# Hybrid attention and mLSTM transformer block with squared-ReLU feed-forward

A Trainium2 kernel in Tile, and a series of changes to it. Each change is traced through the code, then its result is given.

The kernel runs one block over 256 tokens of width 2048: attention with rotary tables, an mLSTM with convolved queries and keys, gated branch mixing, a residual and a squared-ReLU feed-forward. A list of `steps` pairs weight sources with a matmul part and a post part. Except at the one step with three sources, the main loop loads and splits the weights of step i into `whi` and `wlo` tiles, then runs the matmuls and the post of step i - 1. Activations are kept as a high and a low plane, in `xw` before the mix and in `hw` after it, and `hw` takes the single slot of `xw`. Dependencies between tiles order the engines, slots per tag bound how far work runs ahead, and `keep_in_program_order` pins selected instructions.

## The inputs

The reference program's inputs, by name, type and shape:

~~~text
x: float32 [1, 256, 2048]
positions: int32 [1, 256]
norm_mix_pre: float32 [1, 2048]
w_in: float32 [1, 2048, 11272]
conv_w: float32 [1, 4, 2048]
conv_b: float32 [1, 2048]
i_bias: float32 [1, 4]
f_bias: float32 [1, 4]
mlstm_norm: float32 [1, 1024]
w_branch_m: float32 [1, 1024, 2048]
w_branch_a: float32 [1, 1024, 2048]
w_out: float32 [1, 2048, 2048]
norm_mix_post: float32 [1, 2048]
norm_ffn_pre: float32 [1, 2048]
w_up: float32 [1, 2048, 8192]
w_down: float32 [1, 8192, 2048]
norm_ffn_post: float32 [1, 2048]
~~~

## The kernel

This version passes the check below.

~~~python
from contextlib import ExitStack
import concourse.bass as bass
import concourse.tile as tile
from concourse import mybir
from concourse._compat import with_exitstack
from concourse.masks import make_identity
F32 = mybir.dt.float32
F32R = mybir.dt.float32r
I32 = mybir.dt.int32
AF = mybir.ActivationFunctionType
ALU = mybir.AluOpType
AX = mybir.AxisListType
PSUM = bass.MemoryType.PSUM
P = 128
T = 256
D = 2048
KT = D // P
MH, MD = 4, 256
AH, AD = 8, 128
MW = MH * MD
AW = AH * AD
DFF = 4 * D
GW = (AW + 2 * MH) // 3
FCH = 1024
NCH = DFF // FCH
EPS = 1e-6
BIG = 3.0e38
S_POST, S_FFN, S_MN, S_CW, S_CB, S_BIAS, S_IF, S_N = 0, 16, 32, 40, 104, 120, 128, 129
INV_FREQ = (
    1.0, 0.86596435, 0.7498942, 0.64938164, 0.56234133, 0.48696753, 0.4216965, 0.36517414,
    0.31622776, 0.27384198, 0.23713736, 0.2053525, 0.17782794, 0.15399265, 0.13335215, 0.1154782,
    0.1, 0.08659643, 0.074989416, 0.064938165, 0.05623413, 0.048696753, 0.04216965, 0.03651741,
    0.03162278, 0.027384195, 0.023713736, 0.020535251, 0.017782794, 0.015399265, 0.013335215,
    0.01154782, 0.01, 0.008659643, 0.0074989423, 0.0064938166, 0.0056234132, 0.0048696753,
    0.004216965, 0.0036517414, 0.0031622779, 0.0027384197, 0.0023713738, 0.002053525,
    0.0017782794, 0.0015399265, 0.0013335214, 0.001154782, 0.001, 0.00086596434, 0.0007498942,
    0.00064938166, 0.0005623413, 0.0004869675, 0.0004216965, 0.0003651741, 0.0003162278,
    0.00027384196, 0.00023713738, 0.0002053525, 0.00017782794, 0.00015399265, 0.00013335215,
    0.00011547819,
)
TWO_PI = (6.28125, 0.0019350051879882812, 3.019813448190689e-07, 1.0253376273028358e-11)
INV_2PI = 0.15915494309189535
PI = 3.14159265358979
RND = 1.5 * 2.0 ** 23
def _order():
    o = [("av", g, u) for g in range(3) for u in range(4)]
    for h in range(AH):
        o += [("q", h), ("k", h)]
        if h % 2:
            o.append(("mv", 0, h // 2))
    light = [("mv", 1, u) for u in range(4)] + [("mo", c) for c in range(8)]
    light += [("gm", 0), ("ga", 0), ("gm", 1), ("ga", 1)]
    for h in range(MH):
        for j, n in enumerate(("mq", "mq", "mk", "mk")):
            o += [(n, 2 * h + j % 2), light[4 * h + j]]
    o += [("gm", 2), ("ga", 2), ("gm", 3), ("ga", 3)]
    for c in range(KT):
        o.append(("br", c))
        if c + 4 < KT:
            o += [("gm", c + 4), ("ga", c + 4)]
    return o
@with_exitstack
def tile_hybrid_block(ctx, tc, xT, pos, pre, small, wa, wi, wo, wu, wd, wpost, out):
    nc = tc.nc
    V, S, G, PE = nc.vector, nc.scalar, nc.gpsimd, nc.tensor
    const = ctx.enter_context(tc.tile_pool(name="const", bufs=1))
    wp = ctx.enter_context(tc.tile_pool(name="wp", bufs=1))
    tmp = ctx.enter_context(tc.tile_pool(name="tmp", bufs=2))
    tiny = ctx.enter_context(tc.tile_pool(name="tiny", bufs=4))
    pa = ctx.enter_context(tc.tile_pool(name="pa", bufs=1))
    pb = ctx.enter_context(ExitStack())
    pt = pb.enter_context(tc.tile_pool(name="pt", bufs=1))
    pacc = ctx.enter_context(tc.tile_pool(name="pacc", bufs=5, space=PSUM))
    psm = ctx.enter_context(tc.tile_pool(name="psm", bufs=3, space=PSUM))
    def t256():
        return tmp.tile([P, T], F32, name="t256", tag="t256", bufs=6)
    def acc_tile():
        return pacc.tile([P, 512], F32, name="acc", tag="acc")
    def sm_tile():
        return psm.tile([P, 512], F32, name="sm", tag="sm")
    ident = const.tile([P, P], F32, name="ident")
    ones = const.tile([P, P], F32, name="ones")
    amask = const.tile([P, 384], F32, name="amask")
    mmask = const.tile([P, 384], F32, name="mmask")
    pre_in = const.tile([P, KT], F32, name="pre_in")
    sm_in = const.tile([P, S_N], F32, name="sm_in")
    x = const.tile([P, KT, T], F32, name="x")
    rcol = const.tile([P, 2], F32, name="rcol")
    rbc = const.tile([P, T], F32, name="rbc")
    cosr = pt.tile([P, T], F32, name="cosr")
    sinr = pt.tile([P, T], F32, name="sinr")
    xw = pa.tile([P, KT, 2, T], F32R, name="xw", tag="xw")
    ha = pa.tile([P, AH, 2, T], F32R, name="ha", tag="ha")
    hm = pa.tile([P, 8, 2, T], F32R, name="hm", tag="hm")
    V.memset(ones, 1.0)
    make_identity(nc, ident)
    G.memset(amask, BIG)
    G.memset(mmask, -BIG)
    for c in (0, 2):
        cs = slice(c * P, (c + 1) * P)
        G.affine_select(out=amask[:, cs], in_=amask[:, cs], pattern=[[-1, P]],
                        compare_op=ALU.is_ge, fill=-BIG, base=0, channel_multiplier=1)
        G.affine_select(out=mmask[:, cs], in_=mmask[:, cs], pattern=[[1, P]],
                        compare_op=ALU.is_ge, fill=BIG, base=0, channel_multiplier=-1)
    def keep_warm(n):
        ps = sm_tile()
        for _ in range(n):
            tc.keep_in_program_order(
                PE.matmul(out=ps[:, 0:P], lhsT=ones, rhs=ones, start=True, stop=True))
    def raw_tile():
        return wp.tile([P, 2048], F32, name="raw", tag="raw", bufs=3)
    def load(src):
        raw = raw_tile()
        nc.sync.dma_start(out=raw[:, 0:src.shape[1]], in_=src)
        return raw
    def split(raw, pool=None, half=1024, pieces=1, between=None):
        parts = []
        for h in range(2):
            if pool is None:
                hi = wp.tile([P, 1024], F32R, name="whi", tag="whi", bufs=4)
                lo = wp.tile([P, 1024], F32R, name="wlo", tag="wlo", bufs=4)
            else:
                hi = pool.tile([P, 1024], F32R, name="ehi", tag="ehi", bufs=2)
                lo = pool.tile([P, 1024], F32R, name="elo", tag="elo", bufs=2)
            n = half // pieces
            for i in range(pieces):
                if between:
                    between(h * pieces + i)
                s = slice(i * n, (i + 1) * n)
                r = raw[:, h * half + i * n:h * half + (i + 1) * n]
                S.copy(out=hi[:, s], in_=r)
                V.tensor_tensor(out=lo[:, s], in0=r, in1=hi[:, s].bitcast(F32), op=ALU.subtract)
            parts.append((hi, lo))
        return parts
    def wk(parts, k, n):
        per = 1024 // n
        hi, lo = parts[k // per]
        s = slice((k % per) * n, (k % per + 1) * n)
        return hi[:, s], lo[:, s]
    def mm_feat(accs, units, mov, k0=0, nk=KT, after_k=None):
        for k in range(nk):
            m = mov(k)
            for acc, parts in zip(accs, units):
                hi, lo = wk(parts, k0 + k, P)
                PE.matmul(out=acc[:, 0:2 * T], lhsT=hi, rhs=m, start=k == 0, stop=False)
                PE.matmul(out=acc[:, 0:T], lhsT=lo, rhs=m[:, 0, :], start=False, stop=k == nk - 1)
            if after_k:
                after_k(k)
    def mm_tok(accs, parts, mov, kbase, start, stop, halves=(0, 1), n=512):
        for k, h in [(k, h) for k in range(4) for h in halves]:
            hi, lo = wk(parts, k, n)
            m = mov(kbase + k)
            ts = slice(h * P, (h + 1) * P)
            acc = accs[h][:, 0:n]
            PE.matmul(out=acc, lhsT=m[:, 0, ts], rhs=hi, start=start and k == 0, stop=False)
            PE.matmul(out=acc, lhsT=m[:, 1, ts], rhs=hi, start=False, stop=False)
            PE.matmul(out=acc, lhsT=m[:, 0, ts], rhs=lo, start=False, stop=stop and k == 3)
    def mm_feat_one(acc, parts, mov):
        for k in range(KT):
            m = mov(k)
            hi, lo = wk(parts, k, P)
            PE.matmul(out=acc[:, 0:T], lhsT=hi, rhs=m[:, 0, :], start=k == 0, stop=False)
            PE.matmul(out=acc[:, 0:T], lhsT=hi, rhs=m[:, 1, :], start=False, stop=False)
            PE.matmul(out=acc[:, 0:T], lhsT=lo, rhs=m[:, 0, :], start=False, stop=k == KT - 1)
    def both(acc):
        b = t256()
        S.copy(out=b, in_=acc[:, T:2 * T])
        s = t256()
        V.tensor_tensor(out=s, in0=acc[:, 0:T], in1=b, op=ALU.add)
        return s
    def split_act(dst, src, scale):
        S.activation(out=dst[:, 0, :], in_=src, func=AF.Copy, scale=scale)
        V.scalar_tensor_tensor(out=dst[:, 1, :], in0=src, scalar=scale,
                               in1=dst[:, 0, :].bitcast(F32), op0=ALU.mult, op1=ALU.subtract)
    def newton(dst, y, v, n):
        a = tiny.tile([P, n], F32, name="rs_a", tag="rs_a")
        V.scalar_tensor_tensor(out=a, in0=y, scalar=-0.5, in1=y, op0=ALU.mult, op1=ALU.mult)
        V.tensor_tensor(out=a, in0=a, in1=v, op=ALU.mult)
        V.scalar_tensor_tensor(out=dst, in0=a, scalar=1.5, in1=y, op0=ALU.add, op1=ALU.mult)
    def rsqrt(dst, v, n):
        i = tiny.tile([P, n], I32, name="rs_i", tag="rs_i")
        y = tiny.tile([P, n], F32, name="rs_y", tag="rs_y")
        V.tensor_single_scalar(out=i, in_=v.bitcast(I32), scalar=1, op=ALU.logical_shift_right)
        V.tensor_scalar(out=y.bitcast(I32), in0=i, scalar1=-1.0, scalar2=float(0x5F3759DF),
                        op0=ALU.mult, op1=ALU.add)
        for it in range(3):
            newton(dst if it == 2 else y, y, v, n)
    def rsqrt_act(dst, v, n, between=None):
        y = tiny.tile([P, n], F32, name="rs_y", tag="rs_y")
        S.activation(out=y, in_=v, func=AF.Sqrt)
        if between:
            between()
        V.reciprocal(out=y, in_=y)
        newton(dst, y, v, n)
    def col_stats(col, sq, root):
        ps = sm_tile()
        for h in range(2):
            for i, q in enumerate(sq):
                tc.keep_in_program_order(
                    PE.matmul(out=ps[:, 2 * h:2 * h + 2], lhsT=q[:, h * P:(h + 1) * P],
                              rhs=ones[:, 0:2], start=i == 0, stop=i == len(sq) - 1))
        v = tiny.tile([P, 2], F32, name="cs_v", tag="cs_v")
        V.tensor_scalar(out=v, in0=ps[:, 0:4].rearrange("p (h t) -> p h t", t=2)[:, :, 0],
                        scalar1=1.0 / D, scalar2=EPS, op0=ALU.mult, op1=ALU.add)
        root(col, v, 2)
    def bc_row(dst, col):
        ps = sm_tile()
        for h in range(2):
            PE.matmul(out=ps[:, h * P:(h + 1) * P], lhsT=col[:, h:h + 1].to_broadcast([P, P]),
                      rhs=ident, start=True, stop=True)
        S.copy(out=dst, in_=ps[:, 0:T])
    sq = tmp.tile([P, T], F32, name="sq", tag="sq", bufs=1)
    def add_square(k, src):
        if k == 0:
            S.activation(out=sq, in_=src, func=AF.Square)
        else:
            q = t256()
            S.activation(out=q, in_=src, func=AF.Square)
            V.tensor_tensor(out=sq, in0=sq, in1=q, op=ALU.add)
    def x_stats(n):
        for k in range(4 * n, 4 * n + 4):
            add_square(k, x[:, k])
        if n == 3:
            col_stats(rcol, [sq], rsqrt)
            bc_row(rbc, rcol)
    def rope_tables():
        p_i = tmp.tile([P, T], I32, name="p_i", tag="t256", bufs=6)
        nc.sync.dma_start(out=p_i, in_=pos.partition_broadcast(P))
        ang, k, kh, kl = t256(), t256(), t256(), t256()
        V.tensor_copy(out=ang, in_=p_i)
        V.tensor_scalar(out=ang, in0=ang, scalar1=sm_in[:, S_IF:S_IF + 1], scalar2=None,
                        op0=ALU.mult)
        V.tensor_scalar(out=k, in0=ang, scalar1=INV_2PI, scalar2=RND, op0=ALU.mult, op1=ALU.add)
        V.tensor_scalar(out=k, in0=k, scalar1=-RND, scalar2=None, op0=ALU.add)
        V.tensor_scalar(out=kh, in0=k, scalar1=RND * 4096, scalar2=-RND * 4096, op0=ALU.add,
                        op1=ALU.add)
        V.tensor_tensor(out=kl, in0=k, in1=kh, op=ALU.subtract)
        for c in TWO_PI:
            V.scalar_tensor_tensor(out=ang, in0=kh, scalar=-c, in1=ang, op0=ALU.mult, op1=ALU.add)
            V.scalar_tensor_tensor(out=ang, in0=kl, scalar=-c, in1=ang, op0=ALU.mult, op1=ALU.add)
        for dst, sh in ((sinr, 0.0), (cosr, PI / 2)):
            a, w = k, kh
            V.tensor_scalar(out=a, in0=ang, scalar1=sh, scalar2=None, op0=ALU.add)
            V.tensor_scalar(out=w, in0=a, scalar1=PI, scalar2=-2 * PI, op0=ALU.is_gt, op1=ALU.mult)
            V.tensor_tensor(out=a, in0=a, in1=w, op=ALU.add)
            V.tensor_scalar(out=a, in0=a, scalar1=-PI, scalar2=PI, op0=ALU.max, op1=ALU.min)
            S.activation(out=dst, in_=a, func=AF.Sin)
            V.tensor_tensor(out=dst, in0=dst, in1=rbc, op=ALU.mult)
        V.tensor_scalar(out=sinr[64:128], in0=sinr[64:128], scalar1=-1.0, scalar2=None,
                        op0=ALU.mult)
    av = pt.tile([P, 2, AW], F32, name="av", tag="t8k", bufs=1)
    mv = pt.tile([P, 2, MH, MD + 2], F32, name="mv", tag="mv", bufs=1)
    V.memset(mv[:, :, :, MD:MD + 2], 1.0)
    def t384(name):
        return pt.tile([P, 384], F32, name=name, tag="t384", bufs=4)
    def rope(acc):
        s = both(acc)
        o = pt.tile([P, T], F32, name="qka", tag="qka", bufs=4)
        r = t256()
        V.tensor_tensor(out=r[0:64], in0=s[64:128], in1=sinr[64:128], op=ALU.mult)
        V.tensor_tensor(out=r[64:128], in0=s[0:64], in1=sinr[0:64], op=ALU.mult)
        V.tensor_tensor(out=o, in0=s, in1=cosr, op=ALU.mult)
        V.tensor_tensor(out=o, in0=o, in1=r, op=ALU.add)
        return o
    def attend(h, q, k):
        ps = sm_tile()
        PE.matmul(out=ps[:, 0:P], lhsT=q[:, 0:P], rhs=k[:, 0:P], start=True, stop=True)
        PE.matmul(out=ps[:, P:3 * P], lhsT=q[:, P:T], rhs=k, start=True, stop=True)
        s = t384("att_s")
        V.tensor_tensor(out=s, in0=ps[:, 0:384], in1=amask, op=ALU.min)
        m = tiny.tile([P, 2], F32, name="att_m", tag="att_m")
        V.reduce_max(out=m[:, 0:1], in_=s[:, 0:P], axis=AX.X)
        V.reduce_max(out=m[:, 1:2], in_=s[:, P:3 * P], axis=AX.X)
        scale = float(AD) ** -0.5
        V.tensor_scalar(out=m, in0=m, scalar1=-scale, scalar2=None, op0=ALU.mult)
        p = t384("att_p")
        z = tiny.tile([P, 2], F32, name="att_z", tag="att_z")
        S.activation(out=p[:, 0:P], in_=s[:, 0:P], func=AF.Exp, bias=m[:, 0:1], scale=scale,
                     accum_out=z[:, 0:1])
        S.activation(out=p[:, P:384], in_=s[:, P:384], func=AF.Exp, bias=m[:, 1:2], scale=scale,
                     accum_out=z[:, 1:2])
        V.reciprocal(out=z, in_=z)
        S.activation(out=p[:, 0:P], in_=p[:, 0:P], func=AF.Copy, scale=z[:, 0:1])
        S.activation(out=p[:, P:384], in_=p[:, P:384], func=AF.Copy, scale=z[:, 1:2])
        pp = sm_tile()
        for b in range(3):
            PE.transpose(out=pp[:, b * P:(b + 1) * P], in_=p[:, b * P:(b + 1) * P], identity=ident)
        pT = t384("att_pT")
        S.copy(out=pT, in_=pp[:, 0:384])
        po = sm_tile()
        cs = slice(h * AD, (h + 1) * AD)
        PE.matmul(out=po[:, 0:T], lhsT=av[:, 0, cs], rhs=pT[:, 0:T], start=True, stop=False)
        PE.matmul(out=po[:, P:T], lhsT=av[:, 1, cs], rhs=pT[:, T:384], start=False, stop=True)
        S.copy(out=ha[:, h, 0, :], in_=po[:, 0:T])
        V.tensor_tensor(out=ha[:, h, 1, :], in0=po[:, 0:T], in1=ha[:, h, 0, :].bitcast(F32),
                        op=ALU.subtract)
    gr = pt.tile([4, 512], F32, name="gr")
    rows = pt.tile([4, 384], F32, name="rows")
    gtmp = pt.tile([4, 512], F32, name="gtmp")
    rc = pt.tile([P, 4, 4], F32, name="rc")
    so = {}
    def gates(pg):
        g = pt.tile([P, 2, 8], F32, name="g")
        for h in range(2):
            V.scalar_tensor_tensor(out=g[:, h, :], in0=pg[h][:, GW - 8:GW], scalar=rcol[:, h:h + 1],
                                   in1=sm_in[:, S_BIAS:S_BIAS + 8], op0=ALU.mult, op1=ALU.add)
        pr = sm_tile()
        for j in range(2):
            for h in range(2):
                PE.matmul(out=pr[0:4, (2 * j + h) * P:(2 * j + h + 1) * P],
                          lhsT=g[:, h, 4 * j:4 * j + 4], rhs=ident, start=True, stop=True)
        V.tensor_copy(out=gr, in_=pr[0:4, :])
        li, f = gr[:, 0:T], gr[:, T:2 * T]
        a, b = gtmp[:, 0:T], gtmp[:, T:2 * T]
        S.activation(out=a, in_=f, func=AF.Abs)
        S.activation(out=a, in_=a, func=AF.Exp, scale=-1.0)
        S.activation(out=a, in_=a, func=AF.Ln, bias=1.0)
        V.scalar_tensor_tensor(out=f, in0=f, scalar=0.0, in1=a, op0=ALU.min, op1=ALU.subtract)
        for h in range(2):
            hs = slice(h * P, (h + 1) * P)
            V.tensor_tensor_scan(out=b[:, hs], data0=ones[0:4, :], data1=f[:, hs], initial=0.0,
                                 op0=ALU.mult, op1=ALU.add)
        V.tensor_tensor(out=li, in0=li, in1=b, op=ALU.subtract)
        m0, m1 = rows[:, 0:P], rows[:, 2 * P:3 * P]
        V.tensor_tensor_scan(out=m0, data0=li[:, 0:P], data1=li[:, 0:P], initial=0.0,
                             op0=ALU.max, op1=ALU.max)
        mp = pt.tile([4, 1], F32, name="mp")
        V.tensor_tensor(out=mp, in0=b[:, P - 1:P], in1=m0[:, P - 1:P], op=ALU.add)
        V.tensor_tensor_scan(out=m1, data0=li[:, P:T], data1=li[:, P:T], initial=mp,
                             op0=ALU.max, op1=ALU.max)
        V.tensor_scalar(out=rows[:, P:2 * P], in0=m1, scalar1=b[:, P - 1:P], scalar2=None,
                        op0=ALU.subtract)
        V.tensor_tensor(out=f[:, 0:P], in0=b[:, 0:P], in1=m0, op=ALU.add)
        V.tensor_tensor(out=f[:, P:T], in0=b[:, P:T], in1=m1, op=ALU.add)
        pc = sm_tile()
        for j in range(4):
            PE.matmul(out=pc[:, 4 * j:4 * j + 4], lhsT=gr[:, j * P:(j + 1) * P],
                      rhs=ident[0:4, 0:4], start=True, stop=True)
        V.tensor_copy(out=rc[:, 0:2].rearrange("p a b -> p (a b)"), in_=pc[:, 0:8])
        S.activation(out=rc[:, 2:4].rearrange("p a b -> p (a b)"), in_=pc[:, 8:16], func=AF.Exp,
                     scale=-1.0)
    def conv(cb, dst, acc):
        s = both(acc)
        m = pt.tile([P, T + 4], F32, name="cv_m", tag="cv_m", bufs=2)
        V.memset(m[:, 0:4], 0.0)
        V.tensor_tensor(out=m[:, 4:], in0=s, in1=rbc, op=ALU.mult)
        o = t256()
        w = sm_in[:, S_CW + 4 * cb:S_CW + 4 * cb + 4]
        S.activation(out=o, in_=m[:, 1:T + 1], func=AF.Identity, scale=w[:, 0:1],
                     bias=sm_in[:, S_CB + cb:S_CB + cb + 1])
        for j in range(1, 4):
            V.scalar_tensor_tensor(out=o, in0=m[:, 1 + j:T + 1 + j], scalar=w[:, j:j + 1], in1=o,
                                   op0=ALU.mult, op1=ALU.add)
        t = t256()
        S.activation(out=t, in_=o, func=AF.Tanh, scale=0.5)
        V.scalar_tensor_tensor(out=dst, in0=t, scalar=1.0, in1=o, op0=ALU.add, op1=ALU.mult)
    def mo_post(c, acc):
        if c == 0:
            so["t"] = pt.tile([P, 8, T], F32, name="sig_o", tag="t8k", bufs=1)
        s = both(acc)
        V.tensor_tensor(out=s, in0=s, in1=rbc, op=ALU.mult)
        S.activation(out=so["t"][:, c], in_=s, func=AF.Tanh, scale=0.5)
    def mlstm(h, qk):
        pbc = sm_tile()
        PE.matmul(out=pbc[:, 0:384], lhsT=ident[0:4, h:h + 1].to_broadcast([4, P]), rhs=rows,
                  start=True, stop=True)
        e = t384("ml_e")
        V.scalar_tensor_tensor(out=e[:, 0:T], in0=pbc[:, 0:T], scalar=rc[:, 0, h:h + 1],
                               in1=mmask[:, 0:T], op0=ALU.subtract, op1=ALU.max)
        V.scalar_tensor_tensor(out=e[:, T:384], in0=pbc[:, T:384], scalar=rc[:, 1, h:h + 1],
                               in1=mmask[:, T:384], op0=ALU.subtract, op1=ALU.max)
        S.activation(out=e, in_=e, func=AF.Exp, scale=-1.0)
        ps = sm_tile()
        for d in range(2):
            PE.matmul(out=ps[:, 0:T], lhsT=qk[:, 2 + d, 0:P], rhs=qk[:, d, :], start=d == 0,
                      stop=d == 1)
        for d in range(2):
            PE.matmul(out=ps[:, T:384], lhsT=qk[:, 2 + d, P:T], rhs=qk[:, d, P:T], start=d == 0,
                      stop=d == 1)
        s = t384("ml_s")
        V.scalar_tensor_tensor(out=s, in0=ps[:, 0:384], scalar=0.25 * MD ** -0.5, in1=e,
                               op0=ALU.mult, op1=ALU.mult)
        hn = pt.tile([P, 2, MD + 2], F32, name="hn", tag="hn", bufs=2)
        p0 = sm_tile()
        PE.matmul(out=p0[:, 0:MD + 2], lhsT=s[:, 0:P], rhs=mv[:, 0, h, :], start=True, stop=True)
        S.copy(out=hn[:, 0], in_=p0[:, 0:MD + 2])
        p1 = sm_tile()
        PE.matmul(out=p1[:, 0:MD + 2], lhsT=s[:, P:T], rhs=mv[:, 0, h, :], start=True, stop=False)
        PE.matmul(out=p1[:, 0:MD + 2], lhsT=s[:, T:384], rhs=mv[:, 1, h, :], start=False, stop=True)
        S.copy(out=hn[:, 1], in_=p1[:, 0:MD + 2])
        den = hn[:, :, MD]
        d = tiny.tile([P, 2], F32, name="ml_d", tag="ml_d")
        V.scalar_tensor_tensor(out=d, in0=den, scalar=-1.0, in1=den, op0=ALU.mult, op1=ALU.max)
        V.tensor_tensor(out=d, in0=d, in1=rc[:, 2:4, h], op=ALU.max)
        V.reciprocal(out=d, in_=d)
        v = tiny.tile([P, 2], F32, name="ml_v", tag="ml_v")
        for t in range(2):
            j = t256()
            S.activation(out=j, in_=hn[:, t, 0:MD], func=AF.Square, scale=d[:, t:t + 1],
                         accum_out=v[:, t:t + 1])
        V.tensor_scalar(out=v, in0=v, scalar1=1.0 / MD, scalar2=EPS, op0=ALU.mult, op1=ALU.add)
        r = tiny.tile([P, 2], F32, name="ml_r", tag="ml_r")
        rsqrt(r, v, 2)
        V.tensor_tensor(out=r, in0=r, in1=d, op=ALU.mult)
        for t in range(2):
            S.activation(out=hn[:, t, 0:MD], in_=hn[:, t, 0:MD], func=AF.Copy,
                         scale=r[:, t:t + 1])
        return hn
    def mlstm_out(h, hn):
        for vt in range(2):
            c = 2 * h + vt
            pT = sm_tile()
            for t in range(2):
                PE.transpose(out=pT[:, t * P:(t + 1) * P], in_=hn[:, t, vt * P:(vt + 1) * P],
                             identity=ident)
            y, z = t256(), t256()
            S.activation(out=y, in_=pT[:, 0:T], func=AF.Copy,
                         scale=sm_in[:, S_MN + c:S_MN + c + 1])
            V.scalar_tensor_tensor(out=z, in0=so["t"][:, c], scalar=1.0, in1=y, op0=ALU.add,
                                   op1=ALU.mult)
            split_act(hm[:, c], z, 0.5)
    steps = []
    def feat_step(src, mov, post, after_k=None):
        st = {}
        def mm(units):
            st["a"] = [acc_tile() for _ in units]
            mm_feat(st["a"], units, mov, after_k=after_k)
        steps.append((src if isinstance(src, list) else [src], mm, lambda: post(*st["a"])))
    def xmov(k):
        return xw[:, k]
    tok_acc = {}
    def tok_step(src, name, grp, u, evac, n=512):
        def mm(units):
            if u == 0:
                tok_acc[name] = [acc_tile(), acc_tile()]
            mm_tok(tok_acc[name], units[0], xmov, 4 * u, u == 0, u == 3, n=n)
        def post():
            if u == 3:
                for h in range(2):
                    evac(grp, h, tok_acc[name][h])
        steps.append(([src], mm, post))
    def av_evac(grp, h, acc):
        n = min(GW, AW - grp * GW)
        S.activation(out=av[:, h, grp * GW:grp * GW + n], in_=acc[:, 0:n], func=AF.Copy,
                     scale=rcol[:, h:h + 1])
        if grp == 2:
            pg.append(acc)
    def mv_evac(grp, h, acc):
        for j in range(2):
            S.activation(out=mv[:, h, 2 * grp + j, 0:MD], in_=acc[:, j * MD:(j + 1) * MD],
                         func=AF.Copy, scale=rcol[:, h:h + 1])
    gt = {}
    mg = {}
    pool = {}
    pg = []
    first_av = []
    qka = {}
    qkm = {}
    heads = {}
    def gate_post(name, acc):
        s = both(acc)
        V.tensor_tensor(out=s, in0=s, in1=rbc, op=ALU.mult)
        g = pa.tile([P, T], F32, name="gt", tag="gt", bufs=8)
        S.activation(out=g, in_=s, func=AF.Tanh, scale=0.5)
        gt[name] = g
    def branch_step(src, c):
        st = {}
        def mm(units):
            st["a"], st["m"] = acc_tile(), acc_tile()
            mm_feat([st["a"]], units, lambda k: ha[:, k], k0=0, nk=8)
            mm_feat([st["m"]], units, lambda k: hm[:, k], k0=8, nk=8)
        def post():
            if c == 0:
                pb.close()
                pool["mg"] = pb.enter_context(tc.tile_pool(name="pmg", bufs=1))
            y = []
            for n in "am":
                s = both(st[n])
                V.scalar_tensor_tensor(out=s, in0=gt.pop(("g" + n, c)), scalar=1.0, in1=s,
                                       op0=ALU.add, op1=ALU.mult)
                y.append(s)
            V.tensor_tensor(out=y[0], in0=y[0], in1=y[1], op=ALU.add)
            if c % 2 == 0:
                mg[c // 2] = pool["mg"].tile([P, 2, 2, T], F32R, name=f"mg{c // 2}")
            split_act(mg[c // 2][:, c % 2], y[0], 0.5)
        steps.append(([src], mm, post))
    def conv_post(n, c, acc):
        h, j = c // 2, c % 2 + (2 if n == "mk" else 0)
        if j == 0:
            qkm[h] = pt.tile([P, 4, T], F32, name="qkm", tag="qkm", bufs=2)
        conv(c + (8 if n == "mk" else 0), qkm[h][:, j], acc)
        if j == 3:
            heads[h] = mlstm(h, qkm.pop(h))
    def rope_post(n, h, acc):
        qka[n] = rope(acc)
        if n == "k":
            attend(h, qka.pop("q"), qka.pop("k"))
    def then(f, *args):
        src, mm, post = steps[-1]
        def both_posts():
            post()
            f(*args)
        steps[-1] = (src, mm, both_posts)
    for i, (n, *a) in enumerate(_order()):
        if n == "av":
            evac = av_evac if a[0] == 2 else (lambda g, h, acc: first_av.append((g, h, acc)))
            tok_step(wa[i], n, a[0], a[1], evac, n=GW)
            if 2 < 4 * a[0] + a[1] < 7:
                then(x_stats, 4 * a[0] + a[1] - 3)
            if a == [1, 3]:
                then(lambda: [av_evac(*f) for f in first_av])
            if a == [2, 0]:
                then(rope_tables)
            if a == [2, 3]:
                then(lambda: gates(pg))
        elif n == "mv":
            tok_step(wi[i - 12], n, a[0], a[1], mv_evac)
        elif n in ("q", "k"):
            feat_step(wi[i - 12], xmov, lambda acc, n=n, h=a[0]: rope_post(n, h, acc))
        elif n == "mo":
            feat_step(wi[i - 12], xmov, lambda acc, c=a[0]: mo_post(c, acc))
        elif n in ("mq", "mk"):
            feat_step(wi[i - 12], xmov, lambda acc, n=n, c=a[0]: conv_post(n, c, acc))
        elif n in ("gm", "ga"):
            feat_step(wi[i - 12], xmov, lambda acc, n=n, c=a[0]: gate_post((n, c), acc))
        else:
            branch_step(wi[i - 12], a[0])
        done = {("mo", 1): 0, ("mo", 5): 1, ("ga", 0): 2, ("ga", 2): 3}.get((n, *a))
        if done is not None:
            then(lambda h=done: mlstm_out(h, heads.pop(h)))
    late = {}
    def mgmov(k):
        return mg[k // 2][:, k % 2]
    def mix_post(c, acc):
        if c == 0:
            late["mixw"] = pa.tile([P, KT, T], F32, name="mixw", tag="ha")
        s = both(acc)
        S.activation(out=late["mixw"][:, c], in_=s, func=AF.Copy,
                     scale=sm_in[:, S_POST + c:S_POST + c + 1])
        add_square(c, s)
        if c == 0:
            S.activation(out=tiny.tile([P, 2], F32, name="warm", tag="warm"), in_=sq[:, 0:2],
                         func=AF.Sqrt)
    def last_mix():
        acc, c = late["acc"], KT - 1
        q = t256()
        S.activation(out=q, in_=acc[:, 0:T], func=AF.Square)
        S.activation(out=late["mixw"][:, c], in_=acc[:, 0:T], func=AF.Copy,
                     scale=sm_in[:, S_POST + c:S_POST + c + 1])
        keep_warm(3)
        col_stats(rcol, [sq, q], rsqrt_act)
        keep_warm(6)
        bc_row(rbc, rcol)
        keep_warm(6)
    def residual():
        mixw = late["mixw"]
        hw = late["hw"] = pa.tile([P, KT, 2, T], F32R, name="hw", tag="xw")
        pin = tc.keep_in_program_order
        for k in range(KT + 3):
            if k < KT:
                pin(V.tensor_tensor(out=mixw[:, k], in0=mixw[:, k], in1=rbc, op=ALU.mult))
            if 0 < k <= KT:
                j = k - 1
                pin(V.tensor_tensor(out=x[:, j], in0=x[:, j], in1=mixw[:, j], op=ALU.add))
                S.activation(out=hw[:, j, 0], in_=x[:, j], func=AF.Copy,
                             scale=sm_in[:, S_FFN + j:S_FFN + j + 1])
                late["sq", j] = t256()
                S.activation(out=late["sq", j], in_=x[:, j], func=AF.Square)
            if k > 2:
                j = k - 3
                pin(V.scalar_tensor_tensor(
                    out=hw[:, j, 1], in0=x[:, j], scalar=sm_in[:, S_FFN + j:S_FFN + j + 1],
                    in1=hw[:, j, 0].bitcast(F32), op0=ALU.mult, op1=ALU.subtract))
    for c in range(KT - 1):
        feat_step(wo[c], mgmov, lambda acc, c=c: mix_post(c, acc))
    def mm_last(units):
        late["acc"] = acc_tile()
        mm_feat_one(late["acc"], units[0], mgmov)
    steps.append(([wo[KT - 1]], mm_last, last_mix))
    def open_mlp():
        pb.close()
        pool["f"] = pb.enter_context(tc.tile_pool(name="pf", bufs=1))
        x1 = late["x1"] = pa.tile([P, 2, D], F32, name="x1", tag="ha")
        late["y"] = pa.tile([P, 2, D], F32, name="y", tag="hm")
        late["wp"] = pool["f"].tile([P, D], F32, name="wp_bc")
        nc.sync.dma_start(out=late["wp"], in_=wpost.partition_broadcast(P))
        late["ssq"] = pool["f"].tile([P, 2, 4], F32, name="ssq")
        for k0 in range(0, KT, 4):
            for h in range(2):
                ps = sm_tile()
                for j in range(4):
                    PE.transpose(out=ps[:, j * P:(j + 1) * P], in_=x[:, k0 + j, h * P:(h + 1) * P],
                                 identity=ident)
                S.copy(out=x1[:, h, k0 * P:(k0 + 4) * P], in_=ps)
    ut = {}
    def up_post(j, i, acc):
        s = both(acc)
        V.tensor_tensor(out=s, in0=s, in1=rbc, op=ALU.mult)
        r = t256()
        V.scalar_tensor_tensor(out=r, in0=s, scalar=0.0, in1=s, op0=ALU.max, op1=ALU.mult)
        if i % 4 == 0:
            ut[j, i // 4] = pool["f"].tile([P, 4, 2, T], F32R, name="ut", tag="ut", bufs=4)
        split_act(ut[j, i // 4][:, i % 4], r, 1.0)
    def x1_squares(k):
        if k == 0:
            late["ss"] = [sm_tile(), sm_tile()]
        q = late.pop(("sq", k))
        for h in range(2):
            PE.matmul(out=late["ss"][h][:, 0:2], lhsT=q[:, h * P:(h + 1) * P], rhs=ones[:, 0:2],
                      start=k == 0, stop=k == KT - 1)
    def first_up(*accs):
        v = tiny.tile([P, 2], F32, name="cs_v", tag="cs_v")
        for h in range(2):
            V.tensor_scalar(out=v[:, h:h + 1], in0=late["ss"][h][:, 0:1], scalar1=1.0 / D,
                            scalar2=EPS, op0=ALU.mult, op1=ALU.add)
        rsqrt_act(rcol, v, 2)
        bc_row(rbc, rcol)
        open_mlp()
        for i, acc in enumerate(accs):
            up_post(0, i, acc)
    def hmov(k):
        return late["hw"][:, k]
    def down_step(j, e, v):
        def mm(units):
            if v == 0:
                tok_acc["d"] = [acc_tile(), acc_tile()]
            mm_tok(tok_acc["d"], units[0], umov(j), 4 * v, v == 0, v == 1)
        def post():
            if v == 0:
                return
            y = late["y"]
            es = slice(e * 512, (e + 1) * 512)
            for h in range(2):
                if j == 0:
                    S.copy(out=y[:, h, es], in_=tok_acc["d"][h])
                elif j < NCH - 1:
                    V.tensor_tensor(out=y[:, h, es], in0=tok_acc["d"][h], in1=y[:, h, es],
                                    op=ALU.add)
                else:
                    last_sum(h, e, tok_acc["d"][h])
                    last_scale(h, e)
        steps.append(([wd[8 * j + 2 * e + v]], mm, post))
    def umov(j):
        return lambda k: ut[j, k // 4][:, k % 4]
    def last_sum(h, e, acc):
        y = late["y"][:, h, e * 512:(e + 1) * 512]
        add = V.tensor_tensor(out=y, in0=acc, in1=y, op=ALU.add)
        q = pool["f"].tile([P, 512], F32, name="q512", tag="q512", bufs=1)
        S.activation(out=q, in_=y, func=AF.Square, accum_out=late["ssq"][:, h, e:e + 1])
        return add
    def last_scale(h, e):
        es = slice(e * 512, (e + 1) * 512)
        y = late["y"][:, h, es]
        V.tensor_tensor(out=y, in0=y, in1=late["wp"][:, es], op=ALU.mult)
    def last_step():
        j, e = NCH - 1, 3
        def mm(units):
            late["acc"] = [acc_tile(), acc_tile()]
            for h in range(2):
                for v in range(2):
                    mm_tok(late["acc"], units[v], umov(j), 4 * v, v == 0, v == 1, halves=(h,))
        def post():
            x1, y = late["x1"], late["y"]
            pin = tc.keep_in_program_order
            es = slice(e * 512, (e + 1) * 512)
            part, v, r, yw = [], [], [], []
            for h in range(2):
                p = tiny.tile([P, 1], F32, name="f_p", tag="f_p")
                V.reduce_sum(out=p, in_=late["ssq"][:, h, 0:3], axis=AX.X)
                V.tensor_scalar(out=p, in0=p, scalar1=1.0 / D, scalar2=EPS, op0=ALU.mult,
                                op1=ALU.add)
                part.append(p)
                v.append(tiny.tile([P, 1], F32, name="f_v", tag="f_v"))
                r.append(tiny.tile([P, 1], F32, name="f_r", tag="f_r"))
                yw.append(pool["f"].tile([P, 512], F32, name=f"yw{h}"))
            def total(h):
                pin(last_sum(h, e, late["acc"][h]))
                pin(V.tensor_tensor(out=yw[h], in0=y[:, h, es], in1=late["wp"][:, es],
                                    op=ALU.mult))
            def rstd(h, between):
                pin(V.tensor_scalar(out=v[h], in0=late["ssq"][:, h, 3:4], scalar1=1.0 / D,
                                    scalar2=part[h], op0=ALU.mult, op1=ALU.add))
                rsqrt_act(r[h], v[h], 1, between)
            def write(h, b):
                bs = slice(b * 512, (b + 1) * 512)
                src = yw[h] if b == e else y[:, h, bs]
                pin(V.scalar_tensor_tensor(out=x1[:, h, bs], in0=src, scalar=r[h],
                                           in1=x1[:, h, bs], op0=ALU.mult, op1=ALU.add))
                nc.sync.dma_start(out=out[h * P:(h + 1) * P, bs], in_=x1[:, h, bs])
            total(0)
            rstd(0, lambda: None)
            write(0, 0)
            total(1)
            write(0, 1)
            rstd(1, lambda: write(0, 2))
            for b in range(4):
                write(1, b)
            write(0, 3)
        steps.append(([wd[8 * j + 6], wd[8 * j + 7]], mm, post))
    for j in range(NCH + 1):
        for i in range(8 if j < NCH else 0):
            if j == 0 and i < 3:
                if i == 0:
                    feat_step([wu[0], wu[1], wu[2]], hmov, first_up, after_k=x1_squares)
            else:
                feat_step(wu[8 * j + i], hmov, lambda a, j=j, i=i: up_post(j, i, a))
        for e in range(4 if j > 0 else 0):
            if j == NCH and e == 3:
                last_step()
                break
            for v in range(2):
                down_step(j - 1, e, v)
    def start_load(i, raw):
        for q in range(4):
            k = 4 * i + q
            nc.sync.dma_start(out=x[:, k:k + 1], in_=xT[:, k:k + 1])
            if k == 0:
                nc.scalar.dma_start(out=pre_in, in_=pre)
            nc.sync.dma_start(out=raw[:, q * GW:(q + 1) * GW], in_=wa[i, :, q * GW:(q + 1) * GW])
    def split_x(k):
        split_act(xw[:, k], x[:, k], pre_in[:, k:k + 1])
    keep_warm(8)
    raws = {}
    units = {}
    for i in range(len(steps) + 1):
        if i < len(steps):
            src = steps[i][0]
            if i < 4:
                if i == 3:
                    nc.sync.dma_start(out=sm_in, in_=small)
                raws[i] = raw_tile()
                start_load(i, raws[i])
                units[i] = [split(raws.pop(i), half=2 * GW, pieces=2,
                                   between=lambda q, i=i: split_x(4 * i + q))]
            elif len(src) < 3:
                units[i] = [split(load(s), half=s.shape[1] // 2) for s in src]
            else:
                third = split(load(src[2]), pool["mg"])
                _, mm, post = steps[i - 1]
                mm(units.pop(i - 1))
                post()
                units[i] = [split(load(s)) for s in src[:2]] + [third]
                residual()
                continue
        if i and i - 1 in units:
            _, mm, post = steps[i - 1]
            mm(units.pop(i - 1))
            post()
def _layout(inputs):
    import numpy as np
    def a(n):
        return np.asarray(inputs[n])
    w = a("w_in")[0]
    o = np.cumsum([0, MW, MW, MW, MW, MH, MH, AW, AW, AW, D, D])
    def feat(m):
        k, c = m.shape
        return m.reshape(k // P, P, c // P, P).transpose(2, 1, 0, 3).reshape(c // P, P, k)
    def tok(m, n=512):
        k, c = m.shape
        return (m.reshape(k // 512, 4, P, c // n, n).transpose(3, 0, 2, 1, 4)
                .reshape(-1, P, 4 * n))
    mq, mk, mv, mo, mi, mf, aq, ak, av, gm, ga = (w[:, o[i]:o[i + 1]] for i in range(11))
    br = np.concatenate([feat(a("w_branch_a")[0]), feat(a("w_branch_m")[0])], axis=2)
    wa = tok(np.concatenate([av, mi, mf], axis=1), GW)
    units = {"mv": tok(mv).reshape(2, 4, P, 2048),
             "q": feat(aq), "k": feat(ak), "mq": feat(mq), "mk": feat(mk), "mo": feat(mo),
             "gm": feat(gm), "ga": feat(ga), "br": br}
    wi = np.stack([units[n][tuple(i)] for n, *i in _order()[12:]])
    wd = a("w_down")[0]
    wd = np.concatenate([tok(wd[j * FCH:(j + 1) * FCH]) for j in range(NCH)])
    def col(v):
        return v.reshape(-1, P).T
    cw = a("conv_w")[0].reshape(4, 16, P).transpose(2, 1, 0).reshape(P, 64)
    bias = np.broadcast_to(np.concatenate([a("i_bias")[0], a("f_bias")[0]]), (P, 8))
    invf = np.array(INV_FREQ * 2, np.float32)[:, None]
    small = np.concatenate(
        [col(a("norm_mix_post")[0]), col(a("norm_ffn_pre")[0]),
         col(a("mlstm_norm")[0]), cw, col(a("conv_b")[0]), bias, invf], axis=1)
    xT = a("x")[0].reshape(T, KT, P).transpose(2, 1, 0)
    arrays = [xT, a("positions")[0], col(a("norm_mix_pre")[0]), small, wa, wi, feat(a("w_out")[0]),
              feat(a("w_up")[0]), wd, a("norm_ffn_post")[0]]
    return [np.ascontiguousarray(v) for v in arrays]
_NAMES = ("xT", "pos", "pre", "small", "wa", "wi", "wo", "wu", "wd", "wpost")
def kernel(**inputs):
    import numpy as _np
    import concourse.bacc as _bacc
    import concourse.tile as _tile
    from concourse import mybir as _mybir
    from concourse.bass_utils import run_bass_kernel_spmd as _run
    nc = _bacc.Bacc("TRN2", target_bir_lowering=False, num_devices=1)
    arrays, args = {}, []
    for name, v in zip(_NAMES, _layout(inputs)):
        arrays[f"in_{name}_dram"] = v
        args.append(nc.dram_tensor(f"in_{name}_dram", v.shape, _mybir.dt.from_np(v.dtype),
                                   kind="ExternalInput").ap())
    args.append(nc.dram_tensor("out_0_dram", (T, D), F32, kind="ExternalOutput").ap())
    with _tile.TileContext(nc, schedule_with_timeline_sim=True) as tc:
        tile_hybrid_block(tc, *args)
    r = _run(nc, [arrays], core_ids=[0])
    return _np.asarray(r.results[0]["out_0_dram"]).reshape(1, T, D)
~~~

## The check

Each version is built for the chip and then run in the instruction-level simulator with its race detector on. The run must end, and the outputs must be finite and agree with the reference within bounds. A version can fail by a data race (a PSUM bank conflict among them), a semaphore race, a deadlock, NaN or inf, wrong values, a read of memory that it has not written, or a refusal by the build. The simulator fills memory that was never written with NaN and refuses most reads of bytes that still belong to an earlier tile. Tile gives a tile its slot at its first write; tiles of one tag take their slots in the order in which the code first writes them, while other ready work may be reordered; a deadlock over slots is found when the kernel is built.

## Change 1, to the kernel above

~~~diff
--- before.py
+++ after.py
@@ -571,6 +571,10 @@
                 pin(V.scalar_tensor_tensor(
                     out=hw[:, j, 1], in0=x[:, j], scalar=sm_in[:, S_FFN + j:S_FFN + j + 1],
                     in1=hw[:, j, 0].bitcast(F32), op0=ALU.mult, op1=ALU.subtract))
+                if j % 2 and j < 16:
+                    a = late.pop(("sq", j - 1))
+                    pin(V.tensor_tensor(out=a, in0=a, in1=late["sq", j], op=ALU.add))
+                    late["sq", j] = a
     for c in range(KT - 1):
         feat_step(wo[c], mgmov, lambda acc, c=c: mix_post(c, acc))
     def mm_last(units):
@@ -604,10 +608,12 @@
     def x1_squares(k):
         if k == 0:
             late["ss"] = [sm_tile(), sm_tile()]
-        q = late.pop(("sq", k))
+        q = late.pop(("sq", k), None)
+        if q is None:
+            return
         for h in range(2):
             PE.matmul(out=late["ss"][h][:, 0:2], lhsT=q[:, h * P:(h + 1) * P], rhs=ones[:, 0:2],
-                      start=k == 0, stop=k == KT - 1)
+                      start=k == 1, stop=k == KT - 1)
     def first_up(*accs):
         v = tiny.tile([P, 2], F32, name="cs_v", tag="cs_v")
         for h in range(2):
~~~

The change adds neighbouring square tiles in pairs on the vector engine inside `residual`, and `x1_squares` then runs matmuls only for the summed tiles. Two things are to be checked: whether the six `t256` slots recycle without a pinned add waiting on a slot that only later work frees, and whether the `late["ss"]` accumulation starts at its first matmul and counts all sixteen squares once.

`late["sq", j]` is written by `S.activation` in trip j + 1, and for odd j the new pinned add stands in trip j + 3. The add reads squares j - 1 and j and is the last reader of square j, so it frees that slot. The sum keeps the slot of square j - 1 until the matmuls of `x1_squares(j)`, which follow matmuls on `hw` blocks up to j; the last plane of block j is the pinned instruction just before the add. So when square j wants a slot, all earlier complete pairs can be summed and multiplied by work that reads no later square. Only square j - 1 can be bound to stay, and six slots leave room.

`j` covers 0 to 15, which gives eight adds, each removing an even key and storing the sum under the odd one. Even k finds `None` and returns; odd k multiplies eight sums, sixteen squares once each. The first matmul into each `late["ss"]` bank is at k = 1, where `start=k == 1` is true. Per the Trainium skill's page "PSUM — Partial Sum Buffer", that one overwrites, and the seven after it accumulate.

Verdict: it passes the check.

Result: the version passed the check.

## Change 2, to the kernel above

~~~diff
--- before.py
+++ after.py
@@ -20,7 +20,7 @@
 MW = MH * MD
 AW = AH * AD
 DFF = 4 * D
-GW = (AW + 2 * MH) // 3
+GW, GS = (512, 260, 260), (0, 512, 772)
 FCH = 1024
 NCH = DFF // FCH
 EPS = 1e-6
@@ -133,7 +133,7 @@
             parts.append((hi, lo))
         return parts
     def wk(parts, k, n):
-        per = 1024 // n
+        per = 8 if n == P else 2
         hi, lo = parts[k // per]
         s = slice((k % per) * n, (k % per + 1) * n)
         return hi[:, s], lo[:, s]
@@ -302,7 +302,7 @@
     def gates(pg):
         g = pt.tile([P, 2, 8], F32, name="g")
         for h in range(2):
-            V.scalar_tensor_tensor(out=g[:, h, :], in0=pg[h][:, GW - 8:GW], scalar=rcol[:, h:h + 1],
+            V.scalar_tensor_tensor(out=g[:, h, :], in0=pg[h][:, GW[2] - 8:GW[2]], scalar=rcol[:, h:h + 1],
                                    in1=sm_in[:, S_BIAS:S_BIAS + 8], op0=ALU.mult, op1=ALU.add)
         pr = sm_tile()
         for j in range(2):
@@ -440,8 +440,8 @@
                     evac(grp, h, tok_acc[name][h])
         steps.append(([src], mm, post))
     def av_evac(grp, h, acc):
-        n = min(GW, AW - grp * GW)
-        S.activation(out=av[:, h, grp * GW:grp * GW + n], in_=acc[:, 0:n], func=AF.Copy,
+        n = min(GW[grp], AW - GS[grp])
+        S.activation(out=av[:, h, GS[grp]:GS[grp] + n], in_=acc[:, 0:n], func=AF.Copy,
                      scale=rcol[:, h:h + 1])
         if grp == 2:
             pg.append(acc)
@@ -503,11 +503,11 @@
         steps[-1] = (src, mm, both_posts)
     for i, (n, *a) in enumerate(_order()):
         if n == "av":
-            evac = av_evac if a[0] == 2 else (lambda g, h, acc: first_av.append((g, h, acc)))
-            tok_step(wa[i], n, a[0], a[1], evac, n=GW)
-            if 2 < 4 * a[0] + a[1] < 7:
+            evac = av_evac if a[0] else (lambda g, h, acc: first_av.append((g, h, acc)))
+            tok_step(wa[i, :, 0:4 * GW[a[0]]], n, a[0], a[1], evac, n=GW[a[0]])
+            if 3 <= 4 * a[0] + a[1] < 7:
                 then(x_stats, 4 * a[0] + a[1] - 3)
-            if a == [1, 3]:
+            if a == [1, 2]:
                 then(lambda: [av_evac(*f) for f in first_av])
             if a == [2, 0]:
                 then(rope_tables)
@@ -551,12 +551,12 @@
         col_stats(rcol, [sq, q], rsqrt_act)
         keep_warm(6)
         bc_row(rbc, rcol)
-        keep_warm(6)
+        keep_warm(12)
     def residual():
         mixw = late["mixw"]
         hw = late["hw"] = pa.tile([P, KT, 2, T], F32R, name="hw", tag="xw")
         pin = tc.keep_in_program_order
-        for k in range(KT + 3):
+        for k in range(KT + 2):
             if k < KT:
                 pin(V.tensor_tensor(out=mixw[:, k], in0=mixw[:, k], in1=rbc, op=ALU.mult))
             if 0 < k <= KT:
@@ -566,8 +566,8 @@
                              scale=sm_in[:, S_FFN + j:S_FFN + j + 1])
                 late["sq", j] = t256()
                 S.activation(out=late["sq", j], in_=x[:, j], func=AF.Square)
-            if k > 2:
-                j = k - 3
+            if k > 1:
+                j = k - 2
                 pin(V.scalar_tensor_tensor(
                     out=hw[:, j, 1], in0=x[:, j], scalar=sm_in[:, S_FFN + j:S_FFN + j + 1],
                     in1=hw[:, j, 0].bitcast(F32), op0=ALU.mult, op1=ALU.subtract))
@@ -716,7 +716,8 @@
             nc.sync.dma_start(out=x[:, k:k + 1], in_=xT[:, k:k + 1])
             if k == 0:
                 nc.scalar.dma_start(out=pre_in, in_=pre)
-            nc.sync.dma_start(out=raw[:, q * GW:(q + 1) * GW], in_=wa[i, :, q * GW:(q + 1) * GW])
+            nc.sync.dma_start(out=raw[:, q * 512:(q + 1) * 512],
+                              in_=wa[i, :, q * 512:(q + 1) * 512])
     def split_x(k):
         split_act(xw[:, k], x[:, k], pre_in[:, k:k + 1])
     keep_warm(8)
@@ -730,7 +731,7 @@
                     nc.sync.dma_start(out=sm_in, in_=small)
                 raws[i] = raw_tile()
                 start_load(i, raws[i])
-                units[i] = [split(raws.pop(i), half=2 * GW, pieces=2,
+                units[i] = [split(raws.pop(i), pieces=2,
                                    between=lambda q, i=i: split_x(4 * i + q))]
             elif len(src) < 3:
                 units[i] = [split(load(s), half=s.shape[1] // 2) for s in src]
@@ -761,7 +762,10 @@
                 .reshape(-1, P, 4 * n))
     mq, mk, mv, mo, mi, mf, aq, ak, av, gm, ga = (w[:, o[i]:o[i + 1]] for i in range(11))
     br = np.concatenate([feat(a("w_branch_a")[0]), feat(a("w_branch_m")[0])], axis=2)
-    wa = tok(np.concatenate([av, mi, mf], axis=1), GW)
+    ag = np.concatenate([av, mi, mf], axis=1)
+    wa = np.zeros((12, P, 2048), np.float32)
+    for g in range(3):
+        wa[4 * g:4 * g + 4, :, :4 * GW[g]] = tok(ag[:, GS[g]:GS[g] + GW[g]], GW[g])
     units = {"mv": tok(mv).reshape(2, 4, P, 2048),
              "q": feat(aq), "k": feat(ak), "mq": feat(mq), "mk": feat(mk), "mo": feat(mo),
              "gm": feat(gm), "ga": feat(ga), "br": br}
~~~

The change splits the `av` and gate columns into groups of 512, 260 and 260, evacuates the first group earlier, lengthens one `keep_warm`, and runs the `hw[:, j, 1]` step of `residual` one iteration sooner. Two things are to be checked: whether `wa`, `split`, `wk` and `av_evac` agree on every group's widths and offsets, and whether `residual` still writes every `hw[:, j, 1]` after its inputs.

`GW` adds up to 512 + 260 + 260 = 1032 columns, and `GS` starts the groups at 0, 512 and 772. `_layout` fills `4 * GW[g]` columns per step: 2048, then 1040. Steps 0 to 3 write `raw` in four pieces of 512 and split halves of 1024; the next eight load 1040 columns and split halves of 520. `wk` takes two blocks per half, 0:512 and 512:1024, or 0:260 and 260:520, all written. `av_evac` copies 512, 260 and min(260, 252) = 252 columns, which fills `av` to 1024, and `gates` reads the remaining 252:260.

`x_stats` with 3 and the first evacuation are both attached at [1, 2], in that order, so `rcol` is written before group 0 and, at [1, 3], group 1 read it. Four `acc` tiles are held then, out of five slots.

`range(KT + 2)` runs k to 17, and `j = k - 2` under `if k > 1:` covers 0 to 15. `x[:, j]` and `hw[:, j, 0]` are written in trip j + 1 and read in trip j + 2. The twelve `keep_warm` matmuls share one unread `sm` tile.

Verdict: it passes the check.

Result: the version passed the check.

## Change 3, on top of change 2

~~~diff
--- before.py
+++ after.py
@@ -571,6 +571,10 @@
                 pin(V.scalar_tensor_tensor(
                     out=hw[:, j, 1], in0=x[:, j], scalar=sm_in[:, S_FFN + j:S_FFN + j + 1],
                     in1=hw[:, j, 0].bitcast(F32), op0=ALU.mult, op1=ALU.subtract))
+                if j % 2 and j < 16:
+                    a = late.pop(("sq", j - 1))
+                    pin(V.tensor_tensor(out=a, in0=a, in1=late["sq", j], op=ALU.add))
+                    late["sq", j] = a
     for c in range(KT - 1):
         feat_step(wo[c], mgmov, lambda acc, c=c: mix_post(c, acc))
     def mm_last(units):
@@ -604,10 +608,12 @@
     def x1_squares(k):
         if k == 0:
             late["ss"] = [sm_tile(), sm_tile()]
-        q = late.pop(("sq", k))
+        q = late.pop(("sq", k), None)
+        if q is None:
+            return
         for h in range(2):
             PE.matmul(out=late["ss"][h][:, 0:2], lhsT=q[:, h * P:(h + 1) * P], rhs=ones[:, 0:2],
-                      start=k == 0, stop=k == KT - 1)
+                      start=k == 1, stop=k == KT - 1)
     def first_up(*accs):
         v = tiny.tile([P, 2], F32, name="cs_v", tag="cs_v")
         for h in range(2):
~~~

The change sums the square tiles in pairs inside `residual`, where the `hw[:, j, 1]` step trails by two iterations, and `x1_squares` runs matmuls for odd k only. Two things are to be checked: whether each `late["sq", j]` pair is complete and summed once before `late["ss"]` accumulates it from k equal to 1, and whether the six `t256` slots are freed in an order without a cycle.

Square j is written by `S.activation` in trip j + 1. The pinned add for odd j stands in trip j + 2, so squares j - 1 and j, from trips j and j + 1, are both traced before it. It pops the even key and stores the sum under the odd key. Since j covers 0 to 15, eight sums hold sixteen squares once each. `x1_squares` is called from `mm_feat` after `residual`; at even k it finds `None` and returns, so the first matmul into each of the two `late["ss"]` banks is at k = 1, where `start=k == 1` is true, and the last is at k = 15.

Squares 0 to 5 fill the six `t256` slots. The adds in trips 3, 5, 7 and 9 free squares 1, 3, 5 and 7, which serve squares 6 to 9. Square 10 then finds four sums and squares 8 and 9 in place. The sum of 0 and 1 leaves after `x1_squares(1)`, which needs that sum and stands in the code behind matmuls on `hw` blocks 0 and 1, complete in trip 3. Later sums leave likewise, each after its own pair and blocks, so no release waits for a square still without a slot.

Verdict: it passes the check.

Result: the version passed the check.

## Change 4, on top of change 2

~~~diff
--- before.py
+++ after.py
@@ -505,11 +505,11 @@
         if n == "av":
             evac = av_evac if a[0] else (lambda g, h, acc: first_av.append((g, h, acc)))
             tok_step(wa[i, :, 0:4 * GW[a[0]]], n, a[0], a[1], evac, n=GW[a[0]])
-            if 3 <= 4 * a[0] + a[1] < 7:
-                then(x_stats, 4 * a[0] + a[1] - 3)
-            if a == [1, 2]:
+            if 2 <= 4 * a[0] + a[1] < 6:
+                then(x_stats, 4 * a[0] + a[1] - 2)
+            if a == [1, 1]:
                 then(lambda: [av_evac(*f) for f in first_av])
-            if a == [2, 0]:
+            if a == [1, 1]:
                 then(rope_tables)
             if a == [2, 3]:
                 then(lambda: gates(pg))
@@ -551,12 +551,12 @@
         col_stats(rcol, [sq, q], rsqrt_act)
         keep_warm(6)
         bc_row(rbc, rcol)
-        keep_warm(12)
+        keep_warm(6)
     def residual():
         mixw = late["mixw"]
         hw = late["hw"] = pa.tile([P, KT, 2, T], F32R, name="hw", tag="xw")
         pin = tc.keep_in_program_order
-        for k in range(KT + 2):
+        for k in range(KT + 3):
             if k < KT:
                 pin(V.tensor_tensor(out=mixw[:, k], in0=mixw[:, k], in1=rbc, op=ALU.mult))
             if 0 < k <= KT:
@@ -566,8 +566,8 @@
                              scale=sm_in[:, S_FFN + j:S_FFN + j + 1])
                 late["sq", j] = t256()
                 S.activation(out=late["sq", j], in_=x[:, j], func=AF.Square)
-            if k > 1:
-                j = k - 2
+            if k > 2:
+                j = k - 3
                 pin(V.scalar_tensor_tensor(
                     out=hw[:, j, 1], in0=x[:, j], scalar=sm_in[:, S_FFN + j:S_FFN + j + 1],
                     in1=hw[:, j, 0].bitcast(F32), op0=ALU.mult, op1=ALU.subtract))
~~~

The change moves `x_stats`, the `first_av` evacuation and `rope_tables` to earlier `av` steps, and restores the former `keep_warm` count and three-iteration lag in `residual`. Two things are to be checked: whether `x`, `rcol`, `rbc` and `sm_in` are each written in program order before the moved calls read them, and whether the loop bound in `residual` matches `j = k - 3` so that all of `hw` is written.

`x_stats` with n is now attached at `av` step n + 2, and its post runs in main-loop trip n + 3. `start_load` issues the DMAs of `x[:, 4n]` to `x[:, 4n + 3]` in trip n, three trips before. At [1, 1], step 5, `then` appends `x_stats` with 3, the `first_av` evacuation and `rope_tables`, in that order. The first writes `rcol` through `col_stats` and `rbc` through `bc_row`. The evacuation reads `rcol` and the two group 0 accumulators, which step 3 appended and whose matmuls ended there. `rope_tables` reads `rbc` and `sm_in`, whose DMA is issued in trip 3, against trip 6 for this post. It uses five `t256` tiles, `p_i` included, and the tag has six slots. Group 1 reads `rcol` at [1, 3].

`range(KT + 3)` runs k from 0 to 18, and `j = k - 3` under `if k > 2:` covers 0 to 15, so all sixteen low planes of `hw` are written. Trip j + 1 writes `x[:, j]` and `hw[:, j, 0]`, and the low plane reads them in trip j + 3. `keep_warm(6)` writes one `sm` tile that nothing reads.

Verdict: it passes the check.

Result: the version passed the check.
